# A change to a kernel

A Trainium2 kernel in Tile. Each change is traced through the code before it is run; then its result is given, and at the end why.

## The inputs

From the reference program:

~~~python
D_MODEL = 1024
BATCH = 1
SEQ = 256
DEPTH = 2
D_MIX = D_MODEL
POOL_WIDTH = D_MIX // 4
POOL_WINDOWS = (2, 4, 8, 16)
POOL_GROUP_DIM = POOL_WIDTH // len(POOL_WINDOWS)
NSA_WIDTH = D_MIX - POOL_WIDTH
N_Q_HEADS = 8
HEAD_DIM = NSA_WIDTH // N_Q_HEADS
N_KV_GROUPS = 2
HEADS_PER_GROUP = N_Q_HEADS // N_KV_GROUPS
KV_WIDTH = N_KV_GROUPS * HEAD_DIM
N_BRANCHES = 3
CMP_STRIDE = 16
CMP_BLOCK = 2 * CMP_STRIDE
SLC_BLOCK = 64
N_SELECT = 16
WINDOW = 512
Q_BLOCK = 128
D_FF = 2816
D_IN = POOL_WIDTH + NSA_WIDTH + 6 * KV_WIDTH + N_BRANCHES * N_Q_HEADS
ALPHA = (2.0 * DEPTH) ** 0.25
BETA = (8.0 * DEPTH) ** -0.25
LN_EPS = 1e-5
NEG_BIG = -1e30
SEL_BIG = 1e30
kernel_name = 'hymba_pool_nsa_macaron_deepnorm'
_drawn_inputs = setup_inputs
def setup_inputs(seed: int = 0) -> dict:
    key = jax.random.key(seed)
    k = jax.random.split(key, 24)
    L = DEPTH
    def nrm(kk, shape, scale):
        return jax.random.normal(kk, shape, jnp.float32) * scale
    return {
        'x': nrm(k[0], (BATCH, SEQ, D_MODEL), 1.0),
        'ln1_g': 1.0 + nrm(k[1], (L, D_MODEL), 0.02),
        'ln1_b': nrm(k[2], (L, D_MODEL), 0.02),
        'ffn1_w_gate': nrm(k[3], (L, D_MODEL, D_FF), D_MODEL ** -0.5),
        'ffn1_w_up': nrm(k[4], (L, D_MODEL, D_FF), D_MODEL ** -0.5),
        'ffn1_w_down': nrm(k[5], (L, D_FF, D_MODEL), BETA * D_FF ** -0.5),
        'w_in': nrm(k[6], (L, D_MODEL, D_IN), D_MODEL ** -0.5),
        'b_gate': nrm(k[7], (L, N_BRANCHES * N_Q_HEADS), 0.5),
        'pool_w': nrm(k[8], (L, len(POOL_WINDOWS), POOL_GROUP_DIM, POOL_GROUP_DIM), POOL_GROUP_DIM ** -0.5),
        'pool_scale': 1.0 + nrm(k[9], (L, POOL_WIDTH), 0.02),
        'cmp_pos_k': nrm(k[10], (L, CMP_BLOCK, HEAD_DIM), 0.02),
        'cmp_k_w1': nrm(k[11], (L, CMP_BLOCK * HEAD_DIM, HEAD_DIM), (CMP_BLOCK * HEAD_DIM) ** -0.5),
        'cmp_k_w2': nrm(k[12], (L, HEAD_DIM, HEAD_DIM), HEAD_DIM ** -0.5),
        'cmp_pos_v': nrm(k[13], (L, CMP_BLOCK, HEAD_DIM), 0.02),
        'cmp_v_w1': nrm(k[14], (L, CMP_BLOCK * HEAD_DIM, HEAD_DIM), (CMP_BLOCK * HEAD_DIM) ** -0.5),
        'cmp_v_w2': nrm(k[15], (L, HEAD_DIM, HEAD_DIM), HEAD_DIM ** -0.5),
        'w_out': nrm(k[16], (L, D_MIX, D_MODEL), BETA * D_MIX ** -0.5),
        'ln2_g': 1.0 + nrm(k[17], (L, D_MODEL), 0.02),
        'ln2_b': nrm(k[18], (L, D_MODEL), 0.02),
        'ffn2_w_gate': nrm(k[19], (L, D_MODEL, D_FF), D_MODEL ** -0.5),
        'ffn2_w_up': nrm(k[20], (L, D_MODEL, D_FF), D_MODEL ** -0.5),
        'ffn2_w_down': nrm(k[21], (L, D_FF, D_MODEL), BETA * D_FF ** -0.5),
        'ln3_g': 1.0 + nrm(k[22], (L, D_MODEL), 0.02),
        'ln3_b': nrm(k[23], (L, D_MODEL), 0.02),
    }
def setup_inputs(seed=0):
    import zlib
    import numpy as np
    out = dict(_drawn_inputs(seed))
    spreads = {}
    factors = {'pool_scale': 8.0,
     'cmp_pos_k': 64.0,
     'cmp_pos_v': 38.362,
     'ln1_b': 3.48,
     'b_gate': 3.957,
     'cmp_k_w1': 3.516,
     'cmp_k_w2': 3.425}
    for name, (base, spread) in spreads.items():
        noise = np.random.default_rng([zlib.crc32(name.encode()), seed]).standard_normal(out[name].shape)
        drawn = base * np.exp(spread * noise) if base else spread * noise
        out[name] = jnp.asarray(drawn.astype(out[name].dtype))
    for name, factor in factors.items():
        out[name] = (out[name] * factor).astype(out[name].dtype)
    return out
~~~

## The kernel

This version passes the check below. Lines that stand in the diff are not repeated here, as marked.

~~~python
from contextlib import ExitStack
import concourse.bass as bass
import concourse.tile as tile
from concourse import mybir
from concourse.masks import make_identity
from concourse._compat import with_exitstack
F32 = mybir.dt.float32
FR = mybir.dt.float32r
BF = mybir.dt.bfloat16
AF = mybir.ActivationFunctionType
OP = mybir.AluOpType
AX = mybir.AxisListType
P = 128
DM = 1024
SEQ = 256
NT = SEQ // P
DEPTH = 2
KC = DM // P
DFF = 2816
FB = 256
NFB = DFF // FB
NFC = DFF // P
HD = 96
NH = 8
HG = 4
NG = 2
POOLW = 256
STRIDE = 16
CB = 32
NC = SEQ // STRIDE - 1
Q0 = POOLW
C0 = Q0 + NH * HD
K0 = C0 + 2 * NG * HD
G0 = K0 + 4 * NG * HD
NGATE = 3 * NH
# ... lines 36 to 42 stand in the diff
          w_in, b_gate, pool_w, pool_scale, cmp_pos_k, cmp_k_w1, cmp_k_w2, cmp_pos_v, cmp_v_w1, cmp_v_w2,
          w_out, ln2_g, ln2_b, ffn2_w_gate, ffn2_w_up, ffn2_w_down, ln3_g, ln3_b, out):
    nc = tc.nc
    def pool(name, bufs, **kw):
        return ctx.enter_context(tc.tile_pool(name=name, bufs=bufs, **kw))
    cp = pool("cp", 1)
    rawp = pool("rawp", 5)
    wp = pool("wp", 8)
    xp = pool("xp", 1)
    xtp = pool("xtp", 2)
    gp = pool("gp", 26)
    pp = pool("pp", 2)
# ... lines 55 to 62 stand in the diff
        return f"{s}_{uid[0]}"
    def g2(shape, dtype=F32, n="g"):
        return gp.tile(shape, dtype, tag="g2", name=nm(n), padded_shape=None)
    ident = cp.tile([P, P], F32, name="ident")
# ... lines 67 to 76 stand in the diff
        nc.gpsimd.memset(a, 0.0)
        nc.gpsimd.affine_select(out=a, in_=a, compare_op=OP.is_ge, fill=NEG, base=t * P - CB + 1,
                                pattern=[[-STRIDE, NC + 1]], channel_multiplier=1)
        nc.gpsimd.memset(a[:, NC:], NEG)
        k = cp.tile([P, NC + 1], F32, name=f"keepm{t}")
        nc.gpsimd.memset(k, 1.0)
        nc.gpsimd.affine_select(out=k, in_=k, compare_op=OP.is_ge, fill=0.0, base=t * P - CB + 1,
                                pattern=[[-STRIDE, NC + 1]], channel_multiplier=1)
        nc.gpsimd.memset(k[:, NC:], 0.0)
        addm.append(a)
        keepm.append(k)
    mhalf = cp.tile([P, 1], F32, name="mhalf")
    nc.gpsimd.memset(mhalf, -0.5)
    bmask = cp.tile([P, HG], F32, name="bmask")
    nc.gpsimd.memset(bmask, 0.0)
    for h in range(HG):
        nc.gpsimd.memset(bmask[32 * h:32 * h + 32, h:h + 1], 0.5)
    winv = cp.tile([P, 2], F32, name="winv")
    cnt = cp.tile([P, 2, P], F32, name="cnt")
    nc.gpsimd.iota(cnt, pattern=[[0, 2], [1, P]], base=1, channel_multiplier=0,
                   allow_small_or_imprecise_dtypes=True)
    for g in range(4):
        rows, c, w = slice(64 * (g % 2), 64 * (g % 2) + 64), g // 2, float(2 << g)
        nc.gpsimd.memset(winv[rows, c:c + 1], 1.0 / w)
        nc.vector.tensor_scalar(cnt[rows, c, :], cnt[rows, c, :], w, None, op0=OP.min)
    nc.vector.reciprocal(cnt, cnt)
    def mm3(ps, xh, xl, wh, wl, first, last):
        nc.tensor.matmul(ps, xh, wh, start=first, stop=False)
        nc.tensor.matmul(ps, xh, wl, start=False, stop=False)
        nc.tensor.matmul(ps, xl, wh, start=False, stop=last)
    def split(src, shape):
        hi = wp.tile(shape, FR, tag="hi", name=nm("hi"))
        lo = wp.tile(shape, FR, tag="lo", name=nm("lo"))
        nc.scalar.activation(hi, src, AF.Copy)
        nc.vector.tensor_tensor(lo, src, hi.bitcast(F32), op=OP.subtract)
# ... lines 112 to 121 stand in the diff
                xtp.tile([P, KC, P], FR, tag="xl", name=nm("xl")))
# ... lines 123 to 129 stand in the diff
            s = slice(half * 4, half * 4 + 4)
            nc.scalar.activation(xh[:, s, :], tp, AF.Copy)
            nc.vector.tensor_tensor(xl[:, s, :], tp, xh[:, s, :].bitcast(F32), op=OP.subtract)
        return xh, xl
    def load_ln(g, b):
        gt = lp.tile([P, DM], F32, tag="lng", name=nm("lng"))
        bt = lp.tile([P, DM], F32, tag="lnb", name=nm("lnb"))
        nc.gpsimd.dma_start(gt, bass.AP(tensor=g.tensor, offset=g.offset, ap=[[0, P], [1, DM]]))
        nc.gpsimd.dma_start(bt, bass.AP(tensor=b.tensor, offset=b.offset, ap=[[0, P], [1, DM]]))
        return gt, bt
    def ln(t, acc, gb):
        gt, bt = gb
        xt = xtok[t]
        st = sp.tile([P, 2, 6], F32, tag="st", name=nm("st"))
        for h in range(2):
            s = slice(h * 512, h * 512 + 512)
            nc.vector.scalar_tensor_tensor(xt[:, s], xt[:, s], ALPHA, acc[h], op0=OP.mult, op1=OP.add)
            nc.vector.bn_stats(st[:, h, :], xt[:, s])
        mv = sp.tile([P, 2], F32, tag="mv", name=nm("mv"))
        nc.vector.bn_aggr(mv, st.rearrange("p a b -> p (a b)"))
        rs = sp.tile([P, 1], F32, tag="rs", name=nm("rs"))
        nc.vector.tensor_scalar(rs, mv[:, 1:2], EPS, None, op0=OP.add)
        nc.gpsimd.tensor_tensor(rs, rs, mhalf, op=OP.pow)
        for h in range(2):
            s = slice(h * 512, h * 512 + 512)
            nc.vector.tensor_scalar(xt[:, s], xt[:, s], mv[:, 0:1], rs, op0=OP.subtract, op1=OP.mult)
# ... lines 156 to 178 stand in the diff
        hT = [[None] * ((NFB + 1) // 2) for _ in range(NT)]
        for blk in range(NFB):
            cols = slice(blk * FB, blk * FB + FB)
            units = []
            for kk in range(KC // 2):
                r = raw([P, 2, 2, FB])
                rows = slice(kk * 2 * P, (kk + 1) * 2 * P)
                nc.sync.dma_start(r[:, 0], wg[rows, cols].rearrange("(k p) n -> p k n", p=P))
# ... lines 187 to 207 stand in the diff
                nc.vector.tensor_tensor(hl[:, s, :], tp, hh[:, s, :].bitcast(F32), op=OP.subtract)
        nxt = [None] * NT
        def after(t, acc):
            ln(t, acc, gb)
            if last:
                nc.sync.dma_start(out[t * P:(t + 1) * P, :], xtok[t])
            else:
                nxt[t] = to_T(t)
        groups = [range(0, 4), range(4, 8), range(8, 12), range(12, 16), range(16, NFC)]
        rows_matmul(wd, groups, lambda t, k: tuple(a[:, k % 4, :] for a in hT[t][k // 4]), after)
        return nxt
    def mixer(l, xT):
        gb = load_ln(ln2_g[l], ln2_b[l])
        bgb = sp.tile([P, NGATE], F32, tag="bgb", name=nm("bgb"), bufs=1)
        bg = b_gate[l]
        nc.gpsimd.dma_start(bgb, bass.AP(tensor=bg.tensor, offset=bg.offset, ap=[[0, P], [1, NGATE]]))
        psc = sp.tile([P, 2], F32, tag="psc", name=nm("psc"), bufs=1)
        for c in range(2):
            nc.gpsimd.dma_start(psc[:, c:c + 1], pool_scale[l][c * P:(c + 1) * P].rearrange("(p o) -> p o", o=1))
        pw = sp.tile([P, 2, P], F32, tag="pw", name=nm("pw"), bufs=1)
        nc.gpsimd.memset(pw, 0.0)
        for g in range(4):
            s = slice(64 * (g % 2), 64 * (g % 2) + 64)
# ... lines 231 to 246 stand in the diff
        wi = w_in[l]
        def w_units(pieces, width):
            units = []
            for k in range(KC):
                r = raw([P, width])
                for d0, n, src in pieces(k):
                    nc.sync.dma_start(r[:, d0:d0 + n] if len(src.shape) == 2
# ... lines 254 to 276 stand in the diff
            nc.vector.tensor_copy(us[1], pss[1])
# ... lines 278 to 289 stand in the diff
            h = NU // 2
            us = usb[t]
            if c + HD <= h:
                return us[0][:, c:c + HD]
            if c >= h:
# ... lines 295 to 405 stand in the diff
            def bc(a):
                return bass.AP(tensor=a.tensor, offset=a.offset, ap=[a.ap[0], [0, HG], a.ap[-1]])
            def cb(a):
                return bass.AP(tensor=a.tensor, offset=a.offset, ap=[a.ap[0], a.ap[-1], [0, NC + 1]])
            m4 = sp.tile([P, HG], F32, tag="m4", name=nm("m4"))
            s4 = sp.tile([P, HG], F32, tag="s4", name=nm("s4"))
            nc.vector.tensor_tensor(e, psc_, bc(addm[t]), op=OP.add)
            nc.vector.tensor_reduce(m4, e, axis=AX.X, op=OP.max)
            nc.vector.tensor_tensor(e, e, cb(m4), op=OP.subtract)
            nc.scalar.activation(e, e, AF.Exp)
            nc.vector.tensor_tensor(e, e, bc(keepm[t]), op=OP.mult)
# ... lines 417 to 465 stand in the diff
            nc.scalar.activation(yh[:, s, :], tpo, AF.Copy)
            nc.vector.tensor_tensor(yl[:, s, :], tpo, yh[:, s, :].bitcast(F32), op=OP.subtract)
        def pooled(t):
            base = HALO + t * P
            n = P + 14
            s2 = sp.tile([P, 2, n], F32, tag="w2s", name=nm("w2s"), bufs=1)
            s4 = sp.tile([P, 2, n], F32, tag="w4s", name=nm("w4s"), bufs=1)
            s8 = sp.tile([P, n], F32, tag="w8s", name=nm("w8s"), bufs=1)
            ws = sp.tile([P, 2, P], F32, tag="ws", name=nm("ws"), bufs=1)
            e = nc.gpsimd
            a = base - 14
            e.tensor_tensor(s2, uT[:, :, a:a + n], uT[:, :, a - 1:a - 1 + n], op=OP.add)
            e.tensor_tensor(s4[:, :, 2:], s2[:, :, 2:], s2[:, :, :n - 2], op=OP.add)
            e.tensor_tensor(s8[:, 6:], s4[:, 1, 6:], s4[:, 1, 2:n - 4], op=OP.add)
            e.tensor_copy(ws[:64, 0, :], s2[:64, 0, 14:])
            e.tensor_copy(ws[64:, 0, :], s4[64:, 0, 14:])
            e.tensor_copy(ws[:64, 1, :], s8[:64, 14:])
            e.tensor_tensor(ws[64:, 1, :], s8[64:, 14:], s8[64:, 6:n - 8], op=OP.add)
            if t == 0:
                e.tensor_tensor(ws, ws, cnt, op=OP.mult)
            else:
# ... lines 487 to 520 stand in the diff
        nc.sync.dma_start(xtok[t], x[t * P:(t + 1) * P, :])
    for t in range(NT):
        xT.append(to_T(t))
    for l in range(DEPTH):
        xT = ffn(ffn1_w_gate[l], ffn1_w_up[l], ffn1_w_down[l], xT, ln1_g[l], ln1_b[l], False)
        xT = mixer(l, xT)
        xT = ffn(ffn2_w_gate[l], ffn2_w_up[l], ffn2_w_down[l], xT, ln3_g[l], ln3_b[l], l == DEPTH - 1)
_INS = ['x', 'ln1_g', 'ln1_b', 'ffn1_w_gate', 'ffn1_w_up', 'ffn1_w_down', 'w_in', 'b_gate', 'pool_w', 'pool_scale',
        'cmp_pos_k', 'cmp_k_w1', 'cmp_k_w2', 'cmp_pos_v', 'cmp_v_w1', 'cmp_v_w2', 'w_out', 'ln2_g', 'ln2_b',
        'ffn2_w_gate', 'ffn2_w_up', 'ffn2_w_down', 'ln3_g', 'ln3_b']
def kernel(**inputs):
    import numpy as _np
    import concourse.bacc as _bacc
    import concourse.tile as _tile
    from concourse import mybir as _mybir
    from concourse.bass_utils import run_bass_kernel_spmd as _run
    nc = _bacc.Bacc("TRN2", target_bir_lowering=False, num_devices=1)
    arrays, args = {}, []
    for name in _INS:
        a = _np.ascontiguousarray(inputs[name])
        if name == 'x':
            a = a.reshape(SEQ, DM)
        arrays[f"in_{name}_dram"] = a
        args.append(nc.dram_tensor(f"in_{name}_dram", a.shape, _mybir.dt.from_np(a.dtype), kind="ExternalInput").ap())
    args.append(nc.dram_tensor("out_0_dram", (SEQ, DM), _mybir.dt.float32, kind="ExternalOutput").ap())
    with _tile.TileContext(nc) as tc:
        trunk(tc, *args)
    r = _run(nc, [arrays], core_ids=[0])
    return r.results[0]["out_0_dram"].reshape(1, SEQ, DM)
~~~

## The check

Each version is built for the chip and then run in the instruction-level simulator with its race detector on. The run must end, and the outputs must be finite and agree with the reference within bounds. A version can fail by a data race, a semaphore race, a deadlock, NaN or inf, wrong values, a read of memory that it has not written, or a refusal by the build. The simulator fills memory that was never written with NaN and refuses most reads of bytes that still belong to an earlier tile. Tile gives a tile its slot at its first write; tiles of one tag take their slots in the order in which the code first writes them, while other ready work may be reordered; a deadlock over slots is found when the kernel is built.

## Change 1, to the kernel above

~~~diff
--- before.py
+++ after.py
@@ -36,7 +36,7 @@
 ALPHA = (2.0 * DEPTH) ** 0.25
 EPS = 1e-5
 NEG = -1e30
-NU = POOLW + 2 * NG * HD + NGATE
+NU = POOLW + 2 * NG * HD
 NQ = HG * HD
 @with_exitstack
 def trunk(ctx: ExitStack, tc: tile.TileContext, x, ln1_g, ln1_b, ffn1_w_gate, ffn1_w_up, ffn1_w_down,
@@ -55,8 +55,7 @@
     hp = pool("hp", 2)
     lp = pool("lp", 1)
     sp = pool("sp", 4)
-    psm = pool("psm", 4, space=bass.MemoryType.PSUM)
-    psa = pool("psa", 4, space=bass.MemoryType.PSUM)
+    pst = pool("pst", 2, space=bass.MemoryType.PSUM)
     uid = [0]
     def nm(s):
         uid[0] += 1
@@ -67,10 +66,12 @@
     make_identity(nc, ident)
     identb = cp.tile([P, P], BF, name="identb")
     nc.vector.tensor_copy(identb, ident)
-    cmask = cp.tile([P, 2, P], BF, name="cmask")
+    sel = cp.tile([P, 32], F32, name="sel")
+    nc.vector.tensor_reduce(sel, ident.rearrange("p (q r) -> p r q", q=4), axis=AX.X, op=OP.add)
+    cmask = cp.tile([P, 4, P], BF, name="cmask")
     nc.gpsimd.memset(cmask, 0.0)
     nc.gpsimd.affine_select(out=cmask, in_=cmask, compare_op=OP.is_ge, fill=NEG, base=0,
-                            pattern=[[0, 2], [-1, P]], channel_multiplier=1)
+                            pattern=[[0, 4], [-1, P]], channel_multiplier=1)
     addm, keepm = [], []
     for t in range(NT):
         a = cp.tile([P, NC + 1], F32, name=f"addm{t}")
@@ -112,10 +113,8 @@
         return hi, lo
     def raw(shape):
         return rawp.tile(shape, F32, tag="raw", name=nm("raw"))
-    def ps_main(shape, n):
-        return psm.tile(shape, F32, tag="mm", name=nm(n))
-    def ps_aux(shape, n, dtype=F32):
-        return psa.tile(shape, dtype, tag="at", name=nm(n))
+    def ps(tag, shape, n):
+        return pst.tile(shape, F32, tag=tag, name=nm(n))
     xtok = [xp.tile([P, DM], F32, name=f"xtok{t}") for t in range(NT)]
     def pair(t):
         return (xtp.tile([P, KC, P], FR, tag="xh", name=nm("xh")),
@@ -123,7 +122,7 @@
     def to_T(t):
         xh, xl = pair(t)
         for half in range(2):
-            tp = ps_aux([P, 4, P], "tpx")
+            tp = ps("D", [P, 4, P], "tpx")
             for c in range(4):
                 k = half * 4 + c
                 nc.tensor.transpose(tp[:, c, :], xtok[t][:, k * P:(k + 1) * P], ident)
@@ -156,23 +155,21 @@
             nc.vector.tensor_tensor(xt[:, s], xt[:, s], gt[:, s], op=OP.mult)
             nc.vector.tensor_tensor(xt[:, s], xt[:, s], bt[:, s], op=OP.add)
     def rows_matmul(w, groups, xT, after):
-        acc = [[ps_main([P, 512], "acc") for _ in range(2)] if t == 0 else None for t in range(NT)]
-        n = sum(len(g) for g in groups)
-        for gi, grp in enumerate(groups):
+        acc = [[ps("AB"[t], [P, 512], "acc") for _ in range(2)] for t in range(NT)]
+        first, final = groups[0][0], groups[-1][-1]
+        for grp in groups:
             units = []
             for k in grp:
                 r = raw([P, DM])
                 nc.sync.dma_start(r, w[k * P:(k + 1) * P, :])
                 units.append(split(r, [P, DM]))
             for t in range(NT):
-                if acc[t] is None:
-                    acc[t] = [ps_main([P, 512], "acc") for _ in range(2)]
                 for k, (wh, wl) in zip(grp, units):
                     xh, xl = xT(t, k)
                     for h in range(2):
                         s = slice(h * 512, h * 512 + 512)
-                        mm3(acc[t][h], xh, xl, wh[:, s], wl[:, s], k == 0, k == n - 1)
-                if gi == len(groups) - 1:
+                        mm3(acc[t][h], xh, xl, wh[:, s], wl[:, s], k == first, k == final)
+                if final in grp:
                     after(t, acc[t])
     def ffn(wg, wu, wd, xT, g, b, last):
         gb = load_ln(g, b)
@@ -187,21 +184,21 @@
                 nc.sync.dma_start(r[:, 1], wu[rows, cols].rearrange("(k p) n -> p k n", p=P))
                 units.append(split(r, [P, 2, 2, FB]))
             for t in range(NT):
-                ps = ps_main([P, 2, FB], "gu")
+                pg = ps("AB"[t], [P, 2, FB], "gu")
                 xh, xl = xT[t]
                 for k in range(KC):
                     wh, wl = units[k // 2]
-                    mm3(ps, xh[:, k, :], xl[:, k, :], wh[:, :, k % 2, :], wl[:, :, k % 2, :], k == 0, k == KC - 1)
+                    mm3(pg, xh[:, k, :], xl[:, k, :], wh[:, :, k % 2, :], wl[:, :, k % 2, :], k == 0, k == KC - 1)
                 th = hp.tile([P, FB], F32, tag="th", name=nm("th"))
-                nc.scalar.activation(th, ps[:, 0, :], AF.Tanh, scale=0.5)
-                nc.vector.scalar_tensor_tensor(th, th, 1.0, ps[:, 0, :], op0=OP.add, op1=OP.mult)
+                nc.scalar.activation(th, pg[:, 0, :], AF.Tanh, scale=0.5)
+                nc.vector.scalar_tensor_tensor(th, th, 1.0, pg[:, 0, :], op0=OP.add, op1=OP.mult)
                 h = hp.tile([P, FB], F32, tag="h", name=nm("h"))
-                nc.vector.scalar_tensor_tensor(h, th, 0.25, ps[:, 1, :], op0=OP.mult, op1=OP.mult)
+                nc.vector.scalar_tensor_tensor(h, th, 0.25, pg[:, 1, :], op0=OP.mult, op1=OP.mult)
                 if blk % 2 == 0:
                     hT[t][blk // 2] = (g2([P, 4, P], FR, "hh"), g2([P, 4, P], FR, "hl"))
                 hh, hl = hT[t][blk // 2]
                 s = slice(2 * (blk % 2), 2 * (blk % 2) + 2)
-                tp = ps_aux([P, 2, P], "tph")
+                tp = ps("C", [P, 2, P], "tph")
                 for c in range(2):
                     nc.tensor.transpose(tp[:, c, :], h[:, c * P:(c + 1) * P], ident)
                 nc.scalar.activation(hh[:, s, :], tp, AF.Copy)
@@ -231,16 +228,11 @@
             nc.gpsimd.dma_start(pw[s, g // 2, s], pool_w[l, g])
         pos_in = sp.tile([CB, 2, HD], F32, tag="pos", name=nm("pos"), bufs=1)
         w2 = sp.tile([HD, 2, HD], F32, tag="w2", name=nm("w2"), bufs=1)
-        w1 = [[], []]
-        for i, (pos, a, b) in enumerate(((cmp_pos_k, cmp_k_w1, cmp_k_w2), (cmp_pos_v, cmp_v_w1, cmp_v_w2))):
+        for i, (pos, b) in enumerate(((cmp_pos_k, cmp_k_w2), (cmp_pos_v, cmp_v_w2))):
             nc.gpsimd.dma_start(pos_in[:, i, :], pos[l])
             nc.gpsimd.dma_start(w2[:, i, :], b[l])
-            for j in range(0, CB, 4):
-                wt = g2([HD, 4, HD], F32, "w1")
-                nc.gpsimd.dma_start(wt, a[l][j * HD:(j + 4) * HD, :].rearrange("(j d) e -> d j e", d=HD))
-                w1[i].append(wt)
         posT = sp.tile([HD, 2, CB], F32, tag="posT", name=nm("posT"), bufs=1)
-        tp = ps_aux([HD, 2, CB], "tppos")
+        tp = ps("D", [HD, 2, CB], "tppos")
         for i in range(2):
             nc.tensor.transpose(tp[:, i, :], pos_in[:, i, :], ident[:CB, :CB])
         nc.scalar.activation(posT, tp, AF.Copy)
@@ -254,23 +246,22 @@
                                       else r[:, d0:d0 + n].rearrange("p (a b) -> p a b", b=HD), src)
                 units.append(split(r, [P, width]))
             return units
-        def project(t, units, width, n):
-            half = width // 2
-            pss = [ps_main([P, half], n) for _ in range(2)]
+        def project(t, units, width, cut, n):
+            cuts = (slice(0, cut), slice(cut, width))
+            pss = [ps("A", [P, s.stop - s.start], n) for s in cuts]
             xh, xl = xT[t]
-            for i in range(2):
-                for k in range(KC):
-                    wh, wl = units[k]
-                    s = slice(i * half, (i + 1) * half)
+            for k in range(KC):
+                wh, wl = units[k]
+                for i, s in enumerate(cuts):
                     mm3(pss[i], xh[:, k, :], xl[:, k, :], wh[:, s], wl[:, s], k == 0, k == KC - 1)
             return pss
-        units = w_units(lambda k: [
+        usb, gates = [], []
+        def w_u():
+            return w_units(lambda k: [
             (0, POOLW, wi[k * P:(k + 1) * P, 0:POOLW]),
-            (POOLW, 2 * NG * HD, wi[k * P:(k + 1) * P, C0:K0]),
-            (POOLW + 2 * NG * HD, NGATE, wi[k * P:(k + 1) * P, G0:G0 + NGATE])], NU)
-        usb, gates = [], []
-        for t in range(NT):
-            pss = project(t, units, NU, "u")
+            (POOLW, 2 * NG * HD, wi[k * P:(k + 1) * P, C0:K0])], NU)
+        def proj_u(t, units):
+            pss = project(t, units, NU, NU // 2, "u")
             us = [g2([P, NU // 2], F32, "usb") for _ in range(2)]
             usb.append(us)
             nc.scalar.activation(us[0], pss[0], AF.Copy)
@@ -278,12 +269,13 @@
         HALO = 16
         uT = sp.tile([P, 2, HALO + SEQ], F32, tag="uT", name=nm("uT"), bufs=1)
         nc.gpsimd.memset(uT[:, :, :HALO], 0.0)
-        blocks = [[g2([HD, 2, STRIDE, NG, nb], F32, "blk") for _ in range(2)] for nb in (7, 8)]
-        kcT = sp.tile([HD, NG, NC + 1], F32, tag="kcT", name=nm("kcT"), bufs=1)
-        nc.gpsimd.memset(kcT, 0.0)
+        blocks = [[g2([HD, STRIDE, NG, NC + 1], F32, "blk") for _ in range(2)] for _ in range(2)]
+        for i in range(2):
+            nc.gpsimd.memset(blocks[i][1][:, :, :, NC:], 0.0)
+        kcT = [sp.tile([HD, NG * (NC + 1)], FR, tag="kcT", name=nm("kcT"), bufs=2) for _ in range(2)]
         yv = sp.tile([HD, NG, HG, 32], F32, tag="yv", name=nm("yv"), bufs=1)
         nc.gpsimd.memset(yv, 0.0)
-        vbd = [[None] * NG for _ in range(NT)]
+        vbd = [None] * NG
         HB = NU // 2 - POOLW
         def cslice(t, i, g):
             c = POOLW + (2 * i + g) * HD
@@ -295,111 +287,158 @@
                 return us[1][:, c - h:c - h + HD]
             return None
         def after_u(t):
-            gl = sp.tile([P, NGATE], F32, tag="gl", name=nm("gl"))
-            nc.vector.tensor_tensor(gl, usb[t][1][:, NU // 2 - NGATE:], bgb, op=OP.add)
-            nc.scalar.activation(gl, gl, AF.Tanh, scale=0.5)
-            nc.vector.tensor_scalar(gl, gl, 0.5, 0.5, op0=OP.mult, op1=OP.add)
-            gates.append(gl)
             st = sp.tile([P, HD], F32, tag="strad", name=nm("strad"), bufs=2)
             h = NU // 2
             nc.gpsimd.tensor_copy(st[:, :h - POOLW], usb[t][0][:, POOLW:h])
             nc.gpsimd.tensor_copy(st[:, h - POOLW:], usb[t][1][:, :HD - (h - POOLW)])
-            tp = ps_aux([HD, 2, 2, P], "tpc")
+            tp = ps("D", [HD, 2, 2, P], "tpc")
             for i in range(2):
                 for g in range(NG):
                     s = cslice(t, i, g)
                     nc.tensor.transpose(tp[:, i, g, :], st if s is None else s, ident)
-            def put(tt, i, ab, n, c0, c1):
-                d = blocks[tt][i][:, ab, :, :, n:n + c1 - c0]
-                sct = tp[:, i, :, c0 * STRIDE:c1 * STRIDE].rearrange("d g (a b) -> d b g a", b=STRIDE)
-                ps = posT[:, i, ab * STRIDE:(ab + 1) * STRIDE]
-                ps = bass.AP(tensor=ps.tensor, offset=ps.offset,
-                             ap=[ps.ap[0], ps.ap[-1], [0, NG], [0, c1 - c0]])
-                nc.vector.tensor_tensor(d, sct, ps, op=OP.add)
             for i in range(2):
-                if t == 0:
-                    put(0, i, 0, 0, 0, 7)
-                    put(0, i, 1, 0, 1, 8)
-                    put(1, i, 0, 0, 7, 8)
-                else:
-                    put(1, i, 0, 1, 0, 7)
-                    put(1, i, 1, 0, 0, 8)
-            tpu = ps_aux([P, 2, P], "tpu")
+                for ab in range(2):
+                    n0, c0 = (0, ab) if t == 0 else (8 - ab, 0)
+                    n = P // STRIDE - c0
+                    d = blocks[i][ab][:, :, :, n0:n0 + n]
+                    sct = tp[:, i, :, c0 * STRIDE:].rearrange("d g (a b) -> d b g a", b=STRIDE)
+                    pt = posT[:, i, ab * STRIDE:(ab + 1) * STRIDE]
+                    pt = bass.AP(tensor=pt.tensor, offset=pt.offset, ap=[pt.ap[0], pt.ap[-1], [0, NG], [0, n]])
+                    nc.vector.tensor_tensor(d, sct, pt, op=OP.add)
+            tpu = ps("D", [P, 2, P], "tpu")
             for c in range(2):
                 nc.tensor.transpose(tpu[:, c, :], usb[t][0][:, c * P:(c + 1) * P], ident)
             nc.scalar.activation(uT[:, :, HALO + t * P:HALO + (t + 1) * P], tpu, AF.Copy)
-            n0, n1 = (0, 7) if t == 0 else (7, NC)
-            nb = n1 - n0
-            ncol = NG * nb
-            ps = ps_aux([NG * 8, 2, HD], "cmp")
+        def compress():
+            NCOL = NG * (NC + 1)
+            pc = ps("B", [P, 2, HD], "cmp")
+            for i, w in enumerate((cmp_k_w1[l], cmp_v_w1[l])):
+                for jt in range(4):
+                    w1 = raw([HD, 8, HD])
+                    nc.sync.dma_start(w1, w[jt * 8 * HD:(jt + 1) * 8 * HD, :].rearrange("(j d) e -> d j e", d=HD))
+                    for j in range(jt * 8, jt * 8 + 8):
+                        q = 32 * (j % 4)
+                        lhs = blocks[i][j // STRIDE][:, j % STRIDE].rearrange("d g n -> d (g n)")
+                        nc.tensor.matmul(pc[q:q + 32, i, :], lhs, w1[:, j % 8, :], start=i == 0 and j < 4,
+                                         stop=j >= CB - 4, skip_group_check=True)
+            part = sp.tile([P, 2, HD], F32, tag="part", name=nm("part"), bufs=1)
+            nc.vector.tensor_copy(part, pc)
+            px = ps("B", [HD, 2, NCOL], "px")
             for i in range(2):
-                for j in range(CB):
-                    lhs = blocks[t][i][:, j // STRIDE, j % STRIDE].rearrange("d g n -> d (g n)")
-                    nc.tensor.matmul(ps[:ncol, i, :], lhs, w1[i][j // 4][:, j % 4, :], start=j == 0, stop=j == CB - 1)
-            xg = sp.tile([NG * 8, 2, HD], F32, tag="xg", name=nm("xg"), bufs=2)
-            yg = sp.tile([NG * 8, 2, HD], F32, tag="yg", name=nm("yg"), bufs=2)
-            nc.vector.tensor_copy(xg[:ncol], ps[:ncol])
-            nc.vector.tensor_tensor(yg[:ncol], xg[:ncol], xg[:ncol], op=OP.mult)
-            nc.vector.tensor_scalar(yg[:ncol], yg[:ncol], 0.044715, 1.0, op0=OP.mult, op1=OP.add)
-            nc.vector.tensor_tensor(yg[:ncol], yg[:ncol], xg[:ncol], op=OP.mult)
-            nc.scalar.activation(yg[:ncol], yg[:ncol], AF.Tanh, scale=0.7978845608028654)
-            nc.vector.scalar_tensor_tensor(xg[:ncol], yg[:ncol], 1.0, xg[:ncol], op0=OP.add, op1=OP.mult)
-            tpy = ps_aux([HD, 2, NG * 8], "tpy")
-            for i in range(2):
-                nc.tensor.transpose(tpy[:, i, :ncol], xg[:ncol, i, :], ident[:ncol, :ncol])
-            yk = sp.tile([HD, NG * 8], F32, tag="yk", name=nm("yk"), bufs=2)
-            nc.scalar.activation(yk[:, :ncol], tpy[:, 0, :ncol], AF.Copy)
+                nc.tensor.matmul(px[:, i, :], part[:, i, :], sel, start=True, stop=True)
+            xg = sp.tile([HD, 2, NCOL], F32, tag="xg", name=nm("xg"), bufs=1)
+            yg = sp.tile([HD, 2, NCOL], F32, tag="yg", name=nm("yg"), bufs=1)
+            nc.vector.tensor_copy(xg, px)
+            nc.vector.tensor_tensor(yg, xg, xg, op=OP.mult)
+            nc.vector.tensor_scalar(yg, yg, 0.044715, 1.0, op0=OP.mult, op1=OP.add)
+            nc.vector.tensor_tensor(yg, yg, xg, op=OP.mult)
+            nc.scalar.activation(yg, yg, AF.Tanh, scale=0.7978845608028654)
+            nc.vector.scalar_tensor_tensor(xg, yg, 1.0, xg, op0=OP.add, op1=OP.mult)
             for g in range(NG):
-                src = tpy[:, 1, g * nb:(g + 1) * nb]
+                src = xg[:, 1, g * (NC + 1):g * (NC + 1) + NC]
                 src = bass.AP(tensor=src.tensor, offset=src.offset, ap=[src.ap[0], [0, HG], src.ap[-1]])
-                nc.vector.tensor_copy(yv[:, g, :, n0:n1], src)
-            pk = ps_aux([HD, NG * 8], "pk")
-            nc.tensor.matmul(pk[:, :ncol], w2[:, 0, :], yk[:, :ncol], start=True, stop=True)
-            nc.vector.tensor_scalar(kcT[:, :, n0:n1], pk[:, :ncol].rearrange("d (g n) -> d g n", g=NG), 0.5, None,
-                                    op0=OP.mult)
+                nc.gpsimd.tensor_copy(yv[:, g, :, :NC], src)
+            pk = ps("B", [HD, NCOL], "pk")
+            nc.tensor.matmul(pk, w2[:, 0, :], xg[:, 0, :], start=True, stop=True)
+            nc.scalar.activation(kcT[0], pk, AF.Copy, scale=0.5)
+            nc.vector.scalar_tensor_tensor(kcT[1], pk, 0.5, kcT[0].bitcast(F32), op0=OP.mult, op1=OP.subtract)
             for g in range(NG):
-                pv = ps_aux([P, HD], "pv")
+                pv = ps("B", [P, HD], "pv")
                 nc.tensor.matmul(pv, yv[:, g].rearrange("d h n -> d (h n)"), w2[:, 1, :], start=True, stop=True)
-                vb = sp.tile([P, HG, HD], F32, tag="vbd", name=nm("vbd"), bufs=4)
+                vb = sp.tile([P, HG, HD], F32, tag="vbd", name=nm("vbd"), bufs=2)
                 a = bass.AP(tensor=pv.tensor, offset=pv.offset, ap=[pv.ap[0], [0, HG], pv.ap[-1]])
                 nc.vector.tensor_tensor(vb, a, bass.AP(tensor=bmask.tensor, offset=bmask.offset,
                                                        ap=[bmask.ap[0], bmask.ap[-1], [0, HD]]), op=OP.mult)
-                vbd[t][g] = vb
-        for t in range(NT):
-            after_u(t)
+                vbd[g] = vb
         kT, kv, qT = {}, {}, {}
         def w_group(g):
             return w_units(lambda k: [
                 (0, NQ, wi[k * P:(k + 1) * P, Q0 + g * NQ:Q0 + (g + 1) * NQ]),
-                (NQ, 4 * HD, wi[k * P:(k + 1) * P, K0:G0].rearrange("p (j g d) -> p j g d", j=4, g=NG)[:, :, g, :])],
-                NQ + 4 * HD)
+                (NQ, 4 * HD, wi[k * P:(k + 1) * P, K0:G0].rearrange("p (j g d) -> p j g d", j=4, g=NG)[:, :, g, :])] +
+                ([(NQ + 4 * HD, NGATE, wi[k * P:(k + 1) * P, G0:G0 + NGATE])] if g == 0 else []),
+                NQ + 4 * HD + (NGATE if g == 0 else 0))
         def qkv(t, g, units):
-            pss = project(t, units, NQ + 4 * HD, "qkv")
+            pss = project(t, units, NQ + 4 * HD + (NGATE if g == 0 else 0), NQ, "qkv")
+            if g == 0:
+                gl = sp.tile([P, NGATE], F32, tag="gl", name=nm("gl"))
+                nc.vector.tensor_tensor(gl, pss[1][:, 4 * HD:], bgb, op=OP.add)
+                nc.scalar.activation(gl, gl, AF.Tanh, scale=0.5)
+                nc.vector.tensor_scalar(gl, gl, 0.5, 0.5, op0=OP.mult, op1=OP.add)
+                gates.append(gl)
             if t == 0:
-                kT[g] = g2([HD, 2, SEQ], F32, "kT")
+                kT[g] = [g2([HD, 2, SEQ], FR, "kT") for _ in range(2)]
             q_sb = g2([P, NQ], F32, "qsb")
             nc.scalar.activation(q_sb, pss[0], AF.Copy, scale=HD ** -0.5)
             kv_sb = g2([P, 4, HD], F32, "kvsb")
-            nc.vector.tensor_copy(kv_sb.rearrange("p a b -> p (a b)"), pss[1])
+            nc.vector.tensor_copy(kv_sb.rearrange("p a b -> p (a b)"), pss[1][:, :4 * HD])
             kv[t, g] = kv_sb
-            tq = ps_aux([HD, HG, P], "tq")
+            tq = ps("D", [HD, HG, P], "tq")
             for h in range(HG):
                 nc.tensor.transpose(tq[:, h, :], q_sb[:, h * HD:(h + 1) * HD], ident)
-            qt = g2([HD, HG, P], F32, "qT")
-            nc.vector.tensor_copy(qt, tq)
-            qT[t, g] = qt
-            tk = ps_aux([HD, 2, P], "tk")
+            tk = ps("D", [HD, 2, P], "tk")
             for b in range(2):
                 nc.tensor.transpose(tk[:, b, :], kv_sb[:, 2 * b, :], ident)
-            nc.scalar.activation(kT[g][:, :, t * P:(t + 1) * P], tk, AF.Copy)
+            qT[t, g] = [g2([HD, HG, P], FR, "qT") for _ in range(2)]
+            kd = [a[:, :, t * P:(t + 1) * P] for a in kT[g]]
+            for (hi, lo), src in ((qT[t, g], tq), (kd, tk)):
+                nc.scalar.activation(hi, src, AF.Copy)
+                nc.vector.tensor_tensor(lo, src, hi.bitcast(F32), op=OP.subtract)
         yT = {}
+        def gate_of(t, g):
+            return gates[t].rearrange("p (h b) -> p h b", b=3)[:, g * HG:(g + 1) * HG, :]
         def attend(t, g):
-            qt = qT[t, g]
+            qh, ql = qT[t, g]
+            kh, kl = kT[g]
             nk = (t + 1) * P
-            po = ps_aux([P, HG, HD], "po")
-            psc_ = ps_aux([P, HG, NC + 1], "sc")
+            y = g2([P, HG, HD], F32, "y")
+            for hs in ((0, 1), (2, 3)) if t == 0 else ((0,), (1,), (2,), (3,)):
+                n = len(hs)
+                sc = ps("C", [P, n, 2, nk], "s")
+                rows = sc.rearrange("p h b k -> p (h b) k")
+                for i, h in enumerate(hs):
+                    for a, k in ((qh, kh), (qh, kl), (ql, kh)):
+                        nc.tensor.matmul(sc[:, i], a[:, h, :], k[:, :, :nk], start=i == 0 and a is qh and k is kh,
+                                         stop=False, skip_group_check=True)
+                nc.tensor.matmul(rows[:, :, t * P:nk], identb, cmask[:, :2 * n, :], start=False, stop=True,
+                                 skip_group_check=True)
+                mx = sp.tile([P, 2 * n], F32, tag="mx", name=nm("mx"))
+                sm = sp.tile([P, 2 * n], F32, tag="sm", name=nm("sm"))
+                nc.vector.tensor_reduce(mx, rows, axis=AX.X, op=OP.max, negate=True)
+                p = pp.tile([P, 2 * n, nk], F32, tag="p", name=nm("p"))
+                for b in range(2 * n):
+                    nc.scalar.activation(p[:, b, :], rows[:, b, :], AF.Exp, bias=mx[:, b:b + 1],
+                                         accum_out=sm[:, b:b + 1])
+                nc.vector.reciprocal(sm, sm)
+                gv = gate_of(t, g)[:, hs[0]:hs[0] + n, 1:3]
+                nc.vector.tensor_tensor(sm.rearrange("p (h b) -> p h b", b=2), sm.rearrange("p (h b) -> p h b", b=2),
+                                        gv, op=OP.mult)
+                tp = ps("D", [P, 4, P], "tp")
+                for b in range(2 * n):
+                    for kb in range(t + 1):
+                        nc.tensor.transpose(tp[:, b * (t + 1) + kb, :], p[:, b, kb * P:(kb + 1) * P], ident)
+                pT = pp.tile([P, 4, P], F32, tag="pT", name=nm("pT"))
+                if hs[0] % 4 == 2:
+                    nc.vector.tensor_copy(pT, tp)
+                else:
+                    nc.scalar.activation(pT, tp, AF.Copy)
+                po = ps("B", [P, 2 * n, HD], "po")
+                for b in range(2 * n):
+                    for kb in range(t + 1):
+                        nc.tensor.matmul(po[:, b, :], pT[:, b * (t + 1) + kb, :], kv[kb, g][:, 2 * (b % 2) + 1, :],
+                                         start=b == 0 and kb == 0, stop=kb == t,
+                                         skip_group_check=True)
+                for i, h in enumerate(hs):
+                    nc.scalar.activation(y[:, h, :], po[:, 2 * i, :], AF.Copy, scale=sm[:, 2 * i:2 * i + 1])
+                    nc.vector.scalar_tensor_tensor(y[:, h, :], po[:, 2 * i + 1, :], sm[:, 2 * i + 1:2 * i + 2],
+                                                   y[:, h, :], op0=OP.mult, op1=OP.add)
+            return y
+        def attend_cmp(t, g, y):
+            qh, ql = qT[t, g]
+            kh, kl = (a[:, g * (NC + 1):(g + 1) * (NC + 1)] for a in kcT)
+            psc_ = ps("B", [P, HG, NC + 1], "sc")
             for h in range(HG):
-                nc.tensor.matmul(psc_[:, h, :], qt[:, h, :], kcT[:, g, :], start=True, stop=True)
+                for a, k in ((qh, kh), (qh, kl), (ql, kh)):
+                    nc.tensor.matmul(psc_[:, h, :], a[:, h, :], k, start=a is qh and k is kh, stop=a is ql)
             pc = pp.tile([P, HG, 32], F32, tag="pc", name=nm("pc"))
             nc.gpsimd.memset(pc[:, :, NC + 1:], 0.0)
             e = pc[:, :, :NC + 1]
@@ -417,49 +456,20 @@
             nc.vector.tensor_reduce(s4, e, axis=AX.X, op=OP.add)
             nc.vector.tensor_scalar(s4, s4, 1e-30, None, op0=OP.max)
             nc.vector.reciprocal(s4, s4)
-            gv = gates[t].rearrange("p (h b) -> p h b", b=3)[:, g * HG:(g + 1) * HG, :]
-            nc.vector.tensor_tensor(s4, s4, gv[:, :, 0], op=OP.mult)
+            nc.vector.tensor_tensor(s4, s4, gate_of(t, g)[:, :, 0], op=OP.mult)
             nc.vector.tensor_tensor(e, e, cb(s4), op=OP.mult)
-            for h in range(HG):
-                ps = ps_aux([P, 2, nk], "s")
-                nc.tensor.matmul(ps, qt[:, h, :], kT[g][:, :, :nk], start=True, stop=False)
-                nc.tensor.matmul(ps[:, :, t * P:nk], identb, cmask, start=False, stop=True)
-                m2 = sp.tile([P, 2], F32, tag="m2", name=nm("m2"))
-                s2 = sp.tile([P, 2], F32, tag="s2", name=nm("s2"))
-                nc.vector.tensor_reduce(m2, ps, axis=AX.X, op=OP.max, negate=True)
-                p = pp.tile([P, 2, nk], F32, tag="p", name=nm("p"))
-                for b in range(2):
-                    nc.scalar.activation(p[:, b, :], ps[:, b, :], AF.Exp, bias=m2[:, b:b + 1],
-                                         accum_out=s2[:, b:b + 1])
-                nc.vector.reciprocal(s2, s2)
-                nc.vector.tensor_tensor(s2, s2, gv[:, h, 1:3], op=OP.mult)
-                for b in range(2):
-                    nc.vector.tensor_scalar(p[:, b, :], p[:, b, :], s2[:, b:b + 1], None, op0=OP.mult)
-                tp = ps_aux([P, 2, t + 1, P], "tp")
-                for b in range(2):
-                    for kb in range(t + 1):
-                        nc.tensor.transpose(tp[:, b, kb, :], p[:, b, kb * P:(kb + 1) * P], ident)
-                pT = pp.tile([P, 2, t + 1, P], F32, tag="pT", name=nm("pT"))
-                if h % 2:
-                    nc.vector.tensor_copy(pT, tp)
-                else:
-                    nc.scalar.activation(pT, tp, AF.Copy)
-                for b in range(2):
-                    for kb in range(t + 1):
-                        nc.tensor.matmul(po[:, h, :], pT[:, b, kb, :], kv[kb, g][:, 2 * b + 1, :],
-                                         start=(h == 0 and b == 0 and kb == 0), stop=False, skip_group_check=True)
-            tpc = ps_aux([P, P], "tpc2")
+            tpc = ps("D", [P, P], "tpc2")
             nc.tensor.transpose(tpc, pc.rearrange("p h n -> p (h n)"), ident)
             pcT = pp.tile([P, P], F32, tag="pcT", name=nm("pcT"))
             nc.scalar.activation(pcT, tpc, AF.Copy)
-            nc.tensor.matmul(po.rearrange("p h d -> p (h d)"), pcT, vbd[t][g].rearrange("p h d -> p (h d)"),
-                             start=False, stop=True, skip_group_check=True)
-            y = g2([P, NQ], F32, "y")
-            nc.scalar.activation(y, po.rearrange("p h d -> p (h d)"), AF.Copy)
+            po = ps("B", [P, NQ], "poc")
+            nc.tensor.matmul(po, pcT, vbd[g].rearrange("p h d -> p (h d)"), start=True, stop=True)
+            y = y.rearrange("p h d -> p (h d)")
+            nc.vector.tensor_tensor(y, y, po, op=OP.add)
             if t not in yT:
                 yT[t] = pair(t)
             yh, yl = yT[t]
-            tpo = ps_aux([P, 3, P], "tpo")
+            tpo = ps("D", [P, 3, P], "tpo")
             for c in range(3):
                 nc.tensor.transpose(tpo[:, c, :], y[:, c * P:(c + 1) * P], ident)
             s = slice(2 + 3 * g, 5 + 3 * g)
@@ -487,34 +497,40 @@
                 for c in range(2):
                     e.tensor_scalar(ws[:, c, :], ws[:, c, :], winv[:, c:c + 1], None, op0=OP.mult)
             e.tensor_tensor(ws, ws, uT[:, :, base:base + P], op=OP.subtract)
-            ps = ps_aux([P, 2, P], "pm")
+            pm = ps("B", [P, 2, P], "pm")
             for c in range(2):
-                nc.tensor.matmul(ps[:, c, :], pw[:, c, :], ws[:, c, :], start=True, stop=True)
+                nc.tensor.matmul(pm[:, c, :], pw[:, c, :], ws[:, c, :], start=True, stop=True)
             if t not in yT:
                 yT[t] = pair(t)
             yh, yl = yT[t]
             for c in range(2):
-                nc.scalar.activation(yh[:, c, :], ps[:, c, :], AF.Copy, scale=psc[:, c:c + 1])
-                nc.vector.scalar_tensor_tensor(yl[:, c, :], ps[:, c, :], psc[:, c:c + 1], yh[:, c, :].bitcast(F32),
+                nc.scalar.activation(yh[:, c, :], pm[:, c, :], AF.Copy, scale=psc[:, c:c + 1])
+                nc.vector.scalar_tensor_tensor(yl[:, c, :], pm[:, c, :], psc[:, c:c + 1], yh[:, c, :].bitcast(F32),
                                                op0=OP.mult, op1=OP.subtract)
         u0 = w_group(0)
+        po = {}
         qkv(0, 0, u0)
+        po[0, 0] = attend(0, 0)
         qkv(1, 0, u0)
-        attend_later = []
+        po[1, 0] = attend(1, 0)
+        uu = w_u()
+        for t in range(NT):
+            proj_u(t, uu)
+            after_u(t)
+        compress()
+        for t in range(NT):
+            attend_cmp(t, 0, po[t, 0])
         u1 = w_group(1)
-        qkv(0, 1, u1)
-        qkv(1, 1, u1)
-        attend(0, 0)
-        attend(0, 1)
-        pooled(0)
-        attend(1, 0)
-        attend(1, 1)
-        pooled(1)
+        for t in range(NT):
+            qkv(t, 1, u1)
+            po[t, 1] = attend(t, 1)
+            attend_cmp(t, 1, po[t, 1])
+            pooled(t)
         nxt = [None] * NT
         def after(t, acc):
             ln(t, acc, gb)
             nxt[t] = to_T(t)
-        rows_matmul(w_out[l], [range(0, KC)], lambda t, k: tuple(a[:, k, :] for a in yT[t]), after)
+        rows_matmul(w_out[l], [(2, 3, 4, 0, 1, 5, 6, 7)], lambda t, k: tuple(a[:, k, :] for a in yT[t]), after)
         return nxt
     xT = []
     for t in range(NT):
~~~

### Trace

1. Hunks in order.
   - `NU` drops the gates: 664 to 640.
   - PSUM pools `psm`/`psa` become `pst`, 2 buffers, tags A, B, C, D.
   - `sel` [128,32] is new; `cmask` grows to [P,4,P].
   - `ps(tag, …)` replaces both helpers; `to_T` uses D.
   - `rows_matmul`: acc in A/B, `first`/`final` taken from the groups.
   - ffn: `pg` in A/B, `tp` in C.
   - Mixer: `w1` preload removed; `project` takes `cut` and loops k outside.
   - `blocks` become [HD,16,NG,16]; `kcT` becomes an FR pair; `vbd` is per group.
   - `after_u` is shortened; `compress` is new; gates move into `qkv` for g==0.
   - K and Q are split into hi/lo; `attend` is divided, with `attend_cmp` separate.
   - `pooled` uses B; the call order changes; w_out runs k as 2,3,4,0,1,5,6,7.

2. PSUM space. Four tags times 2 buffers at one bank each is 8 banks, exactly the Trainium skill's count. Largest tiles: acc 512 fp32 = 2048 B; `sc` at t=0 is 2·2·128·4 = 2048, at t=1 1·2·256·4 = 2048; `tpc` 2·2·128·4 = 2048; qkv pieces 384 and 408 columns. Each fits one bank.

3. `sel` reduces `ident` viewed as "p r q", so sel[p,r] = 1 when p mod 32 = r. It is written after `make_identity` and before use.

4. `rows_matmul`. For w_out, first=2 and final=7, the first and last of the tuple; for wd, 0 and 21. `start=k==first` therefore opens each bank once. Acc for t=0 takes both A slots, t=1 both B slots; `after(0)` needs only D. No tag waits on itself.

5. `NU`=640, h=320. `cslice` (0,0): c=256, 352>320, so None and the straddle tile: 64 columns from us[0] and 32 from us[1], total 96. The others give us[1] columns 32, 128, 224, the last ending at 320. Correct.

6. Are all columns of `blocks` written? ab=0: t=0 writes n 0..7, t=1 writes 8..15. ab=1: t=0 has c0=1, n=7, columns 0..6; t=1 has n0=7, n=8, columns 7..14; column 15 is closed by `memset(blocks[i][1][:, :, :, NC:], 0.0)`. Column 15 of the result is finite and meaningless. `addm` holds NEG there and `keepm` zero, so it drops out; `yv` copies only :NC.

7. `compress` accumulation. lhs is [96,32], output `pc[q:q+32, i, :]`, q = 0,32,64,96. `start=i == 0 and j < 4` fires once per quadrant. By the Trainium skill's PSUM page the clear covers the whole bank in the written quadrant only, so i=1's columns have clear bits: its j=0..3 overwrite and j=4..31 add. Nothing starts again, so i=0's sums survive. Column tiles of one bank with a common row position are permitted on the TensorE page, which lists output partitions 32j. `part` copies all 128 rows, all written. `px` = partᵀ·sel sums the four quadrants. Its two starts share a bank, but i=0 is complete before i=1 and only bits are cleared.

8. GELU runs on [HD,2,32]; the 0.5 is in `scale=0.5` for K and in `bmask` for V. `kcT[1]` reads one PSUM operand and one SBUF operand, legal. gpsimd copies `xg` in SBUF to `yv`, legal. `pv` columns 15..31 of each head come from the `yv` memset.

9. `qkv` gates. Width 384+384+24=792, raw filled by three DMAs. `pss[1]` is 408 wide, gates at 384. `gates` receives t=0 then t=1, each before its `attend`. For g=1 the piece is 384, and `[:, :4 * HD]` still fits.

10. `attend` flags. t=0: hs=(0,1); start only at i=0 with qh·kh clears the bank; the next two products add; i=1 overwrites on clear bits, then adds. The mask matmul adds on rows of 2n=4 by 128. t=1: n=1, columns 128..255 of two rows. `tp` holds 2n(t+1)=4 transposes in both cases, so `pT` reads only written data. `po` starts once and accumulates kb 0,1 in each row. Values use index 2(b%2)+1 and gates 1:3, the same branch order as keys 2b. attend(0,0) reads kT columns :128 only, already written.

11. `attend_cmp` scores: per h, start on qh·kh, stop on ql·kh; a later h's start clears only bits of finished sums. `y` is added to `po`, one PSUM operand.

12. Slots of g2, 26. Through compress: blocks 4, kT 2, kv 2, qT 4, y 2, q_sb 2, usb 4 = 20. Group 1 follows after blocks and usb release. Largest tile 2048 B, unchanged.

13. Suspicion: xtp has 2 slots per tag, both held by xT[0], xT[1], yet `attend_cmp(0, 0)` first writes `yT[0]` before `qkv(0, 1)` reads xT[0] in code order. Does this lock? The yh write is not ready until `project(0,1)` finishes. Project(0,1) needs u1's wp slots, raw slots and two A slots. u1's slots come from uu, freed after proj_u; A is free after proj_u's copies. None needs yT. So it can be scheduled ahead, and xT[0] is released.

14. Continuing: tpo(0,0) and tpo(1,0) may hold both D slots meanwhile. tq(0,1) waits for D, but yT[0] now gets xT[0]'s slots, so tpo(0,0) drains. yT[1] needs project(1,1), which needs A freed by the q_sb and kv_sb copies of (0,1); g2 has room. Group 1 at t=0 runs on the remaining D slot. tpo(0,1) writes yT[0], already placed. Thus the inversion resolves, relying on ready work passing a blocked write, which Tile allows.

15. Other slots. wp: each set has 8 units, and u0's last reader qkv(1,0) precedes w_u. w_out's single group also takes 8. `vbd` and `kcT` at 2 buffers each: layer 1's writes follow layer 0's readers. B is drained by each consumer before a third tile.

16. SBUF: cmask adds 512 B, sel 128, part 768, mx/sm little; vbd loses 3072 B, yk goes, xg/yg drop to one small buffer. Net fall.

17. Forecast. Precision stays near fp32 through three-product splits. The riskiest new access is the first yT write against xT's slots, closed by project(0,1) depending on A, wp and raw but not on yT; the quadrant matmul at q=96 comes second, closed by the 32j rule. No fault is found, so a pass is expected.

Verdict before the run: it passes the check (chance of passing: 82 in 100).

### Result

The version passed the check.

## Why change 1 passed

A near version deadlocked:

~~~text
DeadlockException: Deadlock detected!
Tile xh_509_2546 (needed by I-2552, InstActivation from kernel.py::475) is waiting for a slot of tag 'xh' of pool 'xtp' (bufs=2); all of that tag's slots are held by xh_306_1642, xh_313_1710.
If the tiles on a line above must be live at the same time, raise bufs= for their tag or give some of them another tag.
  line 561, in kernel: with _tile.TileContext(nc, linearize=True) as tc:
~~~

From that version to this one (the hunks that bear on the fault; 8 others are left out):

~~~diff
--- before.py
+++ after.py
@@ -559,5 +560,5 @@
         args.append(nc.dram_tensor(f"in_{name}_dram", a.shape, _mybir.dt.from_np(a.dtype), kind="ExternalInput").ap())
     args.append(nc.dram_tensor("out_0_dram", (SEQ, DM), _mybir.dt.float32, kind="ExternalOutput").ap())
-    with _tile.TileContext(nc, linearize=True) as tc:
+    with _tile.TileContext(nc) as tc:
         trunk(tc, *args)
     r = _run(nc, [arrays], core_ids=[0])
~~~

The place most likely to break is the `xtp` pool, `xtp = pool("xtp", 2)`. Both slots of tag `xh`, and both of `xl`, hold `xT[0]` and `xT[1]`. The new call order runs `attend_cmp(t, 0, po[t, 0])`, whose `nc.scalar.activation(yh[:, s, :], tpo, AF.Copy)` first writes `yT[t]`, before `qkv(t, 1, u1)` reads `xT[t]` for the last time.

`with _tile.TileContext(nc) as tc:` keeps it right. The blocked write waits while the independent `project` matmuls of group 1 go ahead. They need only tag A, the `u1` units and `xT`, none of which depends on `yT`. `project(0,1)` then frees `xT[0]`, and `project(1,1)` frees `xT[1]`.

The near version used `linearize=True`. Its message names an `xh` tile needed by an InstActivation while `xh_306_1642` and `xh_313_1710` hold both slots: likely the two `xT` tiles and the `yh` copy. In the written order of the version above, their last readers stand behind the blocked write; the near version's own call order is among the hunks left out. The deciding rule, that a slot is given at first write while other ready work may be reordered, comes from the stated check. The message comes from the `linearize=True` build, and that flag is read here as keeping written order.

The trace in hindsight. The forecast was right, for the right cause. Steps 13 and 14 decided it: they found the `yT` write ahead of the last `xT` readers and followed `project(0,1)` and `project(1,1)` to the release. No step on which the verdict rests proves false. One wording is wrong: in step 8 it is the rows of `pv`, 15..31 of each head's 32 partitions, that come from the `yv` memset, not its columns; and for step 7 the express leave for column tiles to share one bank is on the PSUM page, while the TensorE page gives the output partitions 32j. Recounted: g2 holds 20 of 26 slots, width 792 fits `raw`, `tpc` is 2048 B, and `vbd` saves 3072 B.

The pass settles the slot doubt of steps 13 and 14 for this build, and that the quadrant accumulation of step 7 gives right values in the simulator. Behaviour on the chip was not run. Steps 13 and 14 rest on the check's reordering statement. Step 16's net fall counts only printed tiles.

To carry over. When a reordered kernel first writes a tile of a full tag before the last readers of the tiles holding it, check that those readers depend on nothing behind the blocked write, and that the context may reorder ready work rather than keep written order with `linearize=True`.
